# A change to a kernel

A Trainium2 kernel in Tile. Each change is traced through the code before it is run; then its result is given, and at the end why.

## The inputs

From the reference program:

~~~python
D_MODEL = 1024
BATCH = 1
SEQ = 512
DEPTH = 1
D_MIX = D_MODEL
N_MIXERS = 4
GROUP_W = D_MIX // N_MIXERS
HEAD_DIM = 64
N_HEADS_G = GROUP_W // HEAD_DIM
SSD_STATE = 128
SSD_CONV = 4
SSD_CHUNK = 128
RWKV_DECAY_LORA = 32
RWKV_A_LORA = 32
RWKV_GATE_LORA = 64
RWKV_GN_EPS = 64e-5
GLA_DK = GROUP_W // 2
GLA_HEAD_K = GLA_DK // N_HEADS_G
GLA_GATE_LORA = 16
GLA_GATE_TAU = 16.0
GLA_CHUNK = 64
MLSTM_CONV = 4
MLSTM_CHUNK = 64
N_EXPERTS = 32
TOP_K = 4
D_EXPERT = D_MODEL
SWIGLU_LIMIT = 7.0
SWIGLU_ALPHA = 1.702
EXPERT_BLOCK = 128
PLE_DIM = 256
DEEPNORM_ALPHA = (2 * DEPTH) ** 0.25
DEEPNORM_BETA = (8 * DEPTH) ** -0.25
LN_EPS = 1e-5
NORM_EPS = 1e-5
SSD_SPLITS = (GROUP_W, GROUP_W, SSD_STATE, SSD_STATE, N_HEADS_G)
RWKV_SPLITS = (GROUP_W, GROUP_W, GROUP_W, RWKV_DECAY_LORA, RWKV_A_LORA, RWKV_GATE_LORA)
GLA_SPLITS = (GLA_DK, GLA_DK, GROUP_W, GLA_GATE_LORA, GROUP_W)
MLSTM_SPLITS = (GROUP_W, GROUP_W, GROUP_W, N_HEADS_G, N_HEADS_G, GROUP_W)
~~~

The reference program's inputs, by name, type and shape:

~~~text
x: float32 [1, 512, 1024]
p: float32 [1, 1, 512, 256]
w_in: float32 [1, 1024, 3484]
w_out: float32 [1, 1024, 1024]
ln1_g: float32 [1, 1024]
ln1_b: float32 [1, 1024]
ssd_conv_w: float32 [1, 4, 512]
ssd_conv_b: float32 [1, 512]
ssd_a_log: float32 [1, 4]
ssd_dt_bias: float32 [1, 4]
ssd_d: float32 [1, 4]
ssd_norm_g: float32 [1, 256]
rwkv_mu: float32 [1, 896]
rwkv_w0: float32 [1, 256]
rwkv_w_up: float32 [1, 32, 256]
rwkv_a0: float32 [1, 256]
rwkv_a_up: float32 [1, 32, 256]
rwkv_g_up: float32 [1, 64, 256]
rwkv_k_k: float32 [1, 256]
rwkv_k_a: float32 [1, 256]
rwkv_r_k: float32 [1, 4, 64]
rwkv_ln_g: float32 [1, 256]
rwkv_ln_b: float32 [1, 256]
gla_gate_up: float32 [1, 16, 128]
gla_gate_b: float32 [1, 128]
gla_norm_g: float32 [1, 256]
mlstm_conv_w: float32 [1, 4, 512]
mlstm_conv_b: float32 [1, 512]
mlstm_i_b: float32 [1, 4]
mlstm_f_b: float32 [1, 4]
mlstm_norm_g: float32 [1, 256]
router_w: float32 [1, 1024, 32]
router_b: float32 [1, 32]
exp_w_gu: float32 [1, 32, 1024, 2048]
exp_b_gu: float32 [1, 32, 2048]
exp_w_down: float32 [1, 32, 1024, 1024]
exp_b_down: float32 [1, 32, 1024]
ple_gate_w: float32 [1, 1024, 1024]
ple_proj: float32 [1, 256, 1024]
ln2_g: float32 [1, 1024]
ln2_b: float32 [1, 1024]
~~~

## The kernel

This version passes the check below. Parts that the changes do not touch are left out, as marked.

~~~python
import math
from contextlib import ExitStack
import concourse.bass as bass
import concourse.tile as tile
from concourse import mybir
from concourse._compat import with_exitstack
F32 = mybir.dt.float32
F32R = mybir.dt.float32r
BF = mybir.dt.bfloat16
I32 = mybir.dt.int32
U32 = mybir.dt.uint32
AF = mybir.ActivationFunctionType
ALU = mybir.AluOpType
PSUM = bass.MemoryType.PSUM
DRAM = bass.MemoryType.DRAM
ALPHA = 2.0 ** 0.25
T = 512
D = 1024
E = 32
NT = 4
KT = 8
C0 = math.exp(-0.5)
SLOTS = {"rb": 14, "xh": 8, "wr": 2, "wh": 2, "wl": 2, "zb": 4, "zc": 7, "yy": 2, "rc": 4, "rd": 6, "mc": 5, "md": 4}
# ... lines 24 to 31 stand in the diff
          "mq0", "mq1", "mk0", "mk1", "gq", "gk"]
BI = {n: i for i, n in enumerate(BLOCKS)}
GROUPS = ["sz", "go", "mv", "gv", "mo"]
GI = {n: i for i, n in enumerate(GROUPS)}
PV = {}
def _pv(name, n):
    PV[name] = (sum(w for _, w in PV.values()), n)
for _n, _w in (("mu", 7), ("w0", 2), ("a0", 2), ("kk", 2), ("ka", 2), ("rk", 2), ("lng", 2), ("lnb", 2),
               ("scw", 16), ("scb", 4), ("ggb", 1), ("mcw", 16), ("mcb", 4)):
    _pv(_n, _w)
NPV = sum(w for _, w in PV.values())
@with_exitstack
def tile_hybrid_trunk(ctx: ExitStack, tc: tile.TileContext, A, out, dbg=None):
    nc = tc.nc
    v, s, g, pe, sy = nc.vector, nc.scalar, nc.gpsimd, nc.tensor, nc.sync
    const = ctx.enter_context(tc.tile_pool(name="const", bufs=1))
    dram = ctx.enter_context(tc.tile_pool(name="dram", bufs=1, space=DRAM))
    ident = const.tile([128, 128], F32, name="ident")
    g.memset(ident, 1.0)
    g.affine_select(out=ident, in_=ident, compare_op=ALU.is_equal, fill=0.0, base=0,
                    pattern=[[-1, 128]], channel_multiplier=1)
    ones = const.tile([128, 128], F32, name="ones")
    v.memset(ones, 1.0)
    tri = const.tile([128, 128], F32, name="tri")
    g.affine_select(out=tri, in_=ones, compare_op=ALU.is_ge, fill=0.0, base=0,
                    pattern=[[1, 128]], channel_multiplier=-1)
    x1d = dram.tile([T, D], F32, name="x1d")
    accd = dram.tile([T, D], F32, name="accd")
    ovt = dram.tile([128, E + 2], F32, name="ovt")
    ove = dram.tile([128, 1], I32, name="ove")
    R = {
        "rankm": const.tile([128, NT, E], F32, name="rankm"),
        "aux": const.tile([128, NT, E, 5], BF, name="aux"),
# ... lines 65 to 72 stand in the diff
        mixers(tc, nc, A, rbp, dram, mix, ctx, ident, ones, tri, x1d, accd, R, dbg)
    if dbg is not None and "acc" not in dbg:
        return
    moe(ctx, tc, nc, A, ident, rbp, R, x1d, accd, ovt, ove, out, dbg)
def _rsqrt(nc, pool, y, x, scale, eps, name):
    v = nc.vector
    z, a = pool.tile(y.shape, F32, name=name + "z"), pool.tile(y.shape, F32, name=name + "a")
    yi = y.bitcast(I32)
    if y.shape[-1] == 1:
        v.tensor_scalar(z, x, -0.5 * scale, -0.5 * eps, op0=ALU.mult, op1=ALU.add)
        v.tensor_scalar(yi, z.bitcast(I32), 1, None, op0=ALU.arith_shift_right)
        v.tensor_scalar(yi, yi, -1.0, 519526879.0, op0=ALU.mult, op1=ALU.add)
        for _ in range(3):
# ... lines 86 to 88 left out
    v.tensor_scalar(z, x, scale, eps, op0=ALU.mult, op1=ALU.add)
    v.tensor_scalar(yi, z.bitcast(I32), 1, None, op0=ALU.arith_shift_right)
    v.tensor_scalar(yi, yi, -1.0, 1597463007.0, op0=ALU.mult, op1=ALU.add)
    for _ in range(3):
# ... lines 93 to 95 left out
def mixers(tc, nc, A, rbp, dram, mix, ctx, ident, ones, tri, x1d, accd, R, dbg):
    v, s, g, pe, sy = nc.vector, nc.scalar, nc.gpsimd, nc.tensor, nc.sync
    mp = mix.enter_context(tc.tile_pool(name="mp", bufs=1))
    wk = mix.enter_context(tc.tile_pool(name="wk", bufs=1))
    wq = mix.enter_context(tc.tile_pool(name="wq", bufs=1))
    early = ExitStack()
    wrp = ctx.enter_context(tc.tile_pool(name="wrp", bufs=1, side="right"))
    wz = early.enter_context(tc.tile_pool(name="wz", bufs=1, side="right"))
    pg = mix.enter_context(tc.tile_pool(name="pg", bufs=1, space=PSUM))
    def tl(tag, shape, name, dtype=F32):
        return {"rb": rbp, "zb": wz, "zc": wz, "rd": wz, "wr": wrp, "yy": wq, "rc": wq, "mc": wq}.get(tag, wk).tile(shape, dtype, name=name, tag=tag, bufs=SLOTS[tag])
    def ps(tag, name):
        return pg.tile([128, 512], F32, name=name, tag=tag, bufs=BANKS[tag])
    def mm(o, l, r, start=True, stop=True, **kw):
# ... lines 110 to 113 left out
    def split(src, shape, name, hi="wh", lo="wl", raw="wr"):
# ... lines 115 to 124 left out
        for _ in range(n):
# ... lines 126 to 130 left out
    x2 = [split(A["xT"][:, 2 * h:2 * h + 2], W2, f"x{h}", "xh", "xh", "zb") for h in range(4)]
# ... lines 132 to 134 left out
    up = mp.tile([128, 256], F32, name="up")
# ... lines 136 to 195 left out
    def finish_tm(name, k, i, y, tag, pt="m"):
# ... lines 197 to 211 left out
        s.activation(dst, p, AF.Copy, scale=omu[:, i:i + 1])
        v.scalar_tensor_tensor(dst[:, 1:], p[:, :511], P("mu", i), dst[:, 1:], op0=ALU.mult, op1=ALU.add)
    HP = [(j, p, slice(64 * p, 64 * p + 64)) for j in range(2) for p in range(2)]
    def rwkv():
# ... lines 216 to 242 left out
        ep, em, eex = tl("rb", W2, "ep"), tl("rb", W2, "em"), sgw
        s.activation(ep, cs, AF.Exp, scale=-C0 / 2)
        s.activation(em, cs, AF.Exp, scale=C0 / 2)
        s.activation(eex, sgw, AF.Exp, scale=-C0 / 2)
# ... lines 247 to 252 left out
        s.activation(rn, rn, AF.Ln, scale=2.0 ** 20)
        s.activation(rn, rn, AF.Exp, scale=-0.5, bias=kb[:, 0:1])
# ... lines 255 to 305 left out
        g.iota(iu, pattern=[[-1, 16], [1, 32]], base=0, channel_multiplier=0)
# ... lines 307 to 315 left out
        for t_, src in zip(td, (Tx, Tn)):
# ... lines 317 to 340 left out
        SP = mp.tile([128, 2, 64], F32, name="SP")
        def turned(c):
            tk = slice(64 * c, 64 * c + 64)
            KT_, VU = tl("rd", [128, 256], "KT"), tl("rd", [128, 4, 64], "VU")
            p_ = ps("o", "kT")
            for j in range(2):
                pe.transpose(p_[:, 128 * j:128 * j + 128], KB[j][:, c].rearrange("p a b -> p (a b)"), ident)
                pe.transpose(p_[0:64, 256 + 128 * j:384 + 128 * j], rv_[:, j, tk], ident)
            s.activation(KT_, p_[:, 0:256], AF.Copy)
            s.activation(VU[0:64].rearrange("p a b -> p (a b)"), p_[0:64, 256:512], AF.Copy)
            return KT_, VU
        ahead = turned(0)
        for c in range(8):
# ... lines 354 to 370 left out
            pu = ps("r", "U")
# ... lines 372 to 384 left out
            for h in range(4):
                mm(pw[0:64, 64 * h:64 * h + 64], G[i][64:128, cc, h, 0], VU[64:128, h], start=False, stop=(h == 3),
                   skip_group_check=True, tile_position=(64, 0))
# ... lines 388 to 421 left out
        s.activation(t, p, AF.Identity, scale=H(w, 4 * i + 3), bias=H(b, i))
# ... lines 423 to 479 left out
        s.activation(ge, ge, AF.Exp, scale=-1.0)
# ... lines 481 to 484 left out
        s.activation(eq, ge, AF.Exp, scale=1.0 / 16)
        s.activation(ge, ge, AF.Exp, scale=-1.0 / 16)
        Z["la"], Z["ge"], Z["eq"] = la, ge, eq
    def wide(src, name, tag="mc"):
# ... lines 489 to 576 left out
    def mlstm():
        mq, mk, vm = Z["mq"], Z["mk"], Z["mv"]
        csp, Gr, one, nm = (tl("rc", [128, 512], n) for n in ("csp", "Gr", "one", "nm"))
# ... lines 580 to 582 left out
        v.tensor_tensor_scan(nm, one, Gr, 0.0, op0=ALU.mult, op1=ALU.max)
# ... lines 584 to 628 left out
    def gla():
# ... lines 630 to 642 left out
        g.tensor_tensor(c64(kd), c64(ki), elast.to_broadcast([128, 8, 64]), op=ALU.mult)
# ... lines 644 to 651 left out
        for c in range(7):
            i, cp = c // 2, c % 2
            r = slice(64 * cp, 64 * cp + 64)
            for h in range(4):
                mm(pc[cp][32 * h:32 * h + 32, 64 * i:64 * i + 64], kdt[r, i, 32 * h:32 * h + 32],
# ... lines 657 to 661 left out
        for c in range(NT):
            tk = slice(128 * c, 128 * c + 128)
            p = ps("m", "ga")
            for i in range(2):
                mm(p[:, 256 * i:256 * i + 256], ki[:, tk], qb[i][:, :, tk])
            at = tl("mc", [128, 4, 128], "at")
            v.tensor_tensor(at, p.rearrange("p (h t) -> p h t", h=4), mbd[:, None].to_broadcast([128, 4, 128]),
                            op=ALU.mult)
            po = ps("m", "go")
            for h in range(4):
                mm(po[:, 64 * h:64 * h + 64], at[:, h], vg[:, c, 64 * h:64 * h + 64], start=(h == 0), stop=(h == 3),
                   skip_group_check=True)
            for cp in range(2):
# ... lines 675 to 677 left out
                for h in range(4):
                    mm(po[64 * cp:64 * cp + 64, 64 * h:64 * h + 64], qb[h // 2][:, h % 2, t64], gs[:, 2 * c + cp],
                       start=False, skip_group_check=True)
# ... lines 681 to 683 left out
            gr = mp.tile([128, 2, 4], F32, name=f"grs{c}")
            s.activation(sq, po[:, 0:256], AF.Square)
            v.tensor_reduce(gr[:, 0], h64_(sq), axis=mybir.AxisListType.X, op=ALU.add)
            rsqrt(gr[:, 1], gr[:, 0], 1.0 / 64, 1e-5, f"gr{c}")
            v.tensor_tensor(h64_(y), h64_(po[:, 0:256]), gr[:, 1, :, None].to_broadcast([128, 4, 64]), op=ALU.mult)
            g.tensor_mul(y, y, Z["go"][:, c])
        finish_tm("y_gla", 4, NT - 1, y, "xh")
    def biases():
# ... lines 692 to 699 stand in the diff
        v.tensor_copy(trib, tri)
        v.tensor_copy(onb, ones)
        for i in range(NT):
            g.memset(R["auxi"][:, i, 0:1], 128.0 * i - EMPTY)
# ... lines 704 to 709 stand in the diff
            for q in range(3):
                sy.dma_start(b0[32 * q:32 * q + 32], A["bias"][:, cc])
            s.activation(bb, b0, AF.Copy)
            for n in (64, 32):
                g.tensor_sub(b0[0:n], b0[0:n], bb[0:n])
                s.activation(bb[0:n], b0[0:n], AF.Copy)
            sy.dma_start(R["biasd"][:, cc], bb)
    late = dbg is None or "x1" in dbg or "acc" in dbg
    xt, L = [], {}
    def residual():
        for n in ("ln1_g", "ln1_b"):
            L[n] = tl("xh", [128, D], n)
            sy.dma_start(L[n], A[n].to_broadcast([128, D]))
        L["rw"] = tl("mc", [128, KT, E], "rw")
        sy.dma_start(L["rw"], A["rw"])
        L["lgt"] = tl("md", [128, NT, E], "lgt")
        L["rb"] = mp.tile([128, E], F32, name="rb")
        sy.dma_start(L["rb"], A["rb"].to_broadcast([128, E]))
        lnT = mp.tile([128, 2, KT], F32, name="lnT")
        sy.dma_start(lnT, A["lnT"])
        L["rwg"] = tl("md", [128, KT, E], "rwg")
        g.tensor_tensor(L["rwg"], L["rw"], lnT[:, 0, :, None].to_broadcast([128, KT, E]), op=ALU.mult)
        p = ps("m", "fold")
        for k in range(KT):
            mm(p[:, 0:E], lnT[:, 1, k:k + 1].to_broadcast([128, 128]), L["rw"][:, k], start=(k == 0), stop=(k == KT - 1))
        for k in range(KT):
            mm(p[:, E:2 * E], ones, L["rwg"][:, k], start=(k == 0), stop=(k == KT - 1))
        L["rs"] = mp.tile([128, E], F32, name="rsum")
        v.tensor_add(L["rb"], L["rb"], p[:, 0:E])
        s.activation(L["rs"], p[:, E:2 * E], AF.Copy)
        for i in range(NT):
            xt.append(tl("xh", [128, D], f"xt{i}"))
            sy.dma_start(xt[i], A["xt"][:, i])
            s.activation(xt[i], xt[i], AF.Copy, scale=ALPHA)
    def mixed(p, i, kq, w, first, last):
# ... lines 745 to 758 left out
    def raw(look=False):
        n = R["n"]
        if n < len(seq) + OPT["ex"]:
            tag = (seq[:-2] + ["pp"] * OPT["ex"] + seq[-2:])[n]
        else:
            tag = seq[(n - OPT["ex"]) % len(seq)]
# ... lines 765 to 768 left out
        return R["pools"][tag].tile([128, D], F32, name="w", tag=tag, bufs=room[tag])
    def ahead(n):
        for _ in range(n):
            R["taken"].append(raw(look=True))
            w = raw()
            sy.dma_start(w, A["we"][0, len(R["pre"])])
            R["pre"].append(w)
    R["pre"], R["raw"], R["n"], R["at"], R["taken"] = [], raw, 0, {}, []
    R["peek"] = lambda: raw(look=True)
    def outproj():
        for h in range(2):
            banks = {}
            for n, kqs in enumerate(((2, 1), (0,))):
                w = [wout(h, kq) for kq in kqs]
                ahead(OPT["pf"].get((n, h), 0))
                for i in reversed(range(NT)):
                    if n == 0:
                        banks[i] = ps("pr"[i % 2], "mix")
                    for kq, u in zip(kqs, w):
                        mixed(banks[i], i, kq, u, kq == 2, kq == 0 and not (h == 1 and OPT["hold"]))
                    if n == 1 and not (h == 1 and OPT["hold"]):
                        added(banks[i], i, h)
        return banks
    mx = R["mx"]
    mi = mp.tile([128, NT, 8], U32, name="mi")
    st = mp.tile([128, NT, 2], F32, name="st")
    ag = mp.tile([128, NT, 2], F32, name="ag")
# ... lines 796 to 802 stand in the diff
                p = banks[i]
                mixed(p, i, 3, w3[h], False, True)
            else:
                p = ps("m" if OPT["hold"] else "pr"[(i + h) % 2], "mix")
                mixed(p, i, 3, w3[h], True, True)
            added(p, i, h, st[:, i, h:h + 1])
        v.tensor_scalar(ag[:, i, 0:1], st[:, i, 0:1], st[:, i, 1:2], -1.0 / D, op0=ALU.add, op1=ALU.mult)
        s.activation(mp.tile([128, D], BF, name="dev", tag="SS"), xt[i], AF.Square, bias=ag[:, i, 0:1], accum_out=ag[:, i, 1:2])
        rsqrt(rs[:, i, 0:1], ag[:, i, 1:2], 1.0 / D, 1e-5, f"ln{i}")
    def apply1(i):
        for h in range(2):
            y, hs = xt[i][:, 512 * h:512 * h + 512], slice(512 * h, 512 * h + 512)
            ln = OPT["lnt"][i][h]
# ... lines 816 to 818 left out
            else:
                if ln == "a":
                    v.tensor_mul(rs[:, i, 1:2], ag[:, i, 0:1], rs[:, i, 0:1])
                    s.activation(y, y, AF.Identity, scale=rs[:, i, 0:1], bias=rs[:, i, 1:2])
# ... lines 823 to 826 left out
        L["x", i] = (s if OPT["xq"] else sy).dma_start(x1d[128 * i:128 * i + 128], xt[i]).ins
        if i and OPT["aq"] == 0:
            (s if OPT["xq"] else sy).dma_start(accd[128 * i:128 * i + 128], xt[i])
        if dbg is not None and "acc" not in dbg:
            sy.dma_start(dbg["x1"][128 * i:128 * i + 128], xt[i])
    def router(i):
        lgt, oh = L["lgt"], R["oh"]
        xT = tl("xh", [128, KT, 128], "xT")
        for h in range(2):
            p = ps("m", "x1T")
            for k in range(4):
                pe.transpose(p[:, 128 * k:128 * k + 128], xt[i][:, 512 * h + 128 * k:512 * h + 128 * k + 128], ident)
            s.activation(flat(xT[:, 4 * h:4 * h + 4]), p, AF.Copy)
# ... lines 840 to 848 left out
        with nc.allow_low_precision(reason="sums of one 1 and three 0"):
# ... lines 850 to 861 left out
    def qk():
        for nm, i in (("mq", 0), ("mk", 2)):
            Z[nm] = tl("rb", W2, nm)
            for j in range(2):
                conv(f"{nm}{j}", "mcw", "mcb", i + j, Z[nm][:, j])
    def mvs():
        Z["mv"] = mp.tile([128, NT, 4, 65], F32, name="mv")
        g.memset(Z["mv"][:, :, :, 64:65], 1.0)
        for i, p in enumerate(projt("mv")):
            s.activation(Z["mv"][:, i, :, 0:64], h64_(p), AF.Copy)
    todo = {"S": small, "A": xs, "B": bc, "Z": lambda: group("sz", "silu"), "D": ssd, "I": biases, "g": go,
            "v": lambda: group("gv", "value"), "L": gla, "q": qk, "m": mvs, "o": lambda: group("mo", "tanh", "rb"),
            "M": mlstm}
    for c in OPT["order"]:
        todo[c]()
    early.close()
    R["bp"] = ctx.enter_context(tc.tile_pool(name="bp", bufs=1, side="right"))
    R["bias"] = R["bp"].tile([96, 3 * D], BF, name="bias")
    R["ring2"] = ctx.enter_context(tc.tile_pool(name="ring2", bufs=RING2, side="right"))
    R["pools"] = {"rb": rbp, "wr": wrp, "r2": R["ring2"]}
    if late:
# ... lines 883 to 885 left out
        ahead(OPT["pf"].get(3, 0))
        sy.dma_start(R["bias"], R["biasd"])
    if not late:
        return
    for i in reversed(range(NT)):
        norm1(i)
        if OPT["ap"] == 1 and i < NT - 1:
            apply1(i + 1)
        router(i)
        if OPT["ap"] == 0:
            apply1(i)
    for i in {0: (), 1: (0,), 2: (3, 2, 1, 0), 3: (0, 3, 2, 1)}[OPT["ap"]]:
        apply1(i)
    if OPT["aq"] >= 2:
# ... lines 900 to 919 stand in the diff
    dp = ctx.enter_context(tc.tile_pool(name="dp", bufs=2))
    R["pools"]["r3"] = ctx.enter_context(tc.tile_pool(name="ring3", bufs=RING3))
    tp = ctx.enter_context(tc.tile_pool(name="tp", bufs=1))
    R["pools"]["pp"] = tp
    ppt = []
# ... lines 925 to 974 stand in the diff
        for q in range(2):
            g.tensor_copy(R["aux"][:, :, :, q], R["auxi"][:, :, q:q + 1].to_broadcast([128, NT, E]))
        for q in range(2, 5):
            v.tensor_copy(R["aux"][:, :, :, q], gw)
# ... lines 979 to 997 stand in the diff
            return True
        tag, n = R["peek"]()
        old = waits.get((tag, n))
# ... lines 1001 to 1007 stand in the diff
    srcs = []
# ... lines 1009 to 1015 stand in the diff
        waits[tag, n] = i
    def pump():
        while len(ring) < len(srcs) and unit(None, srcs[len(ring)]):
            pass
    for i in range(len(srcs)):
        kept[i] = False
    def used(i):
        kept[i] = True
        pump()
    def turned(sources, name):
        p = bank("tr", "tr")
        out = []
        for n, src in enumerate(sources):
# ... lines 1029 to 1053 stand in the diff
                used(base(e) + 2 * k + 1)
    def down(p, e, hT, ks, last):
        m = None
        for k in ks:
            for c in range(4):
                w = ring[base(e) + 16 + k][:, 256 * c:256 * c + 256]
                m = ordered(pe.matmul(p[32 * c:32 * c + 32, 0:256], hT[:, k % 2, 32 * (k // 2):32 * (k // 2) + 32], w,
                                      start=False, stop=(k == KT - 1), tile_position=(0, 32 * c)))
            if last:
                used(base(e) + 16 + k)
        return m
    def swiglu(p):
        a, b, c = (dp.tile([128, 256], F32, name=n, tag=n, bufs=AB) for n in "abc")
        v.tensor_scalar(a, p[:, 0:256], 7.0, None, op0=ALU.min)
        s.activation(c, a, AF.Sigmoid, scale=1.702)
        v.tensor_scalar(b, p[:, 256:512], 7.0, -7.0, op0=ALU.min, op1=ALU.max)
        v.scalar_tensor_tensor(b, b, 1.0, a, op0=ALU.add, op1=ALU.mult)
        v.tensor_mul(b, b, c)
# ... lines 1072 to 1079 stand in the diff
        at = base(OPT["em"]) - 3
        pT, *pw = ring[at:at + 3]
        for i in range(NT):
            ppt.append(tp.tile([128, D], F32, name=f"pp{i}", tag="pp", bufs=NT))
            tk = slice(128 * i, 128 * i + 128)
            for h in range(2):
                p = bank("gu", "emb")
                n = slice(512 * h, 512 * h + 512)
                for k in range(2):
                    ordered(pe.matmul(p, pT[:, 512 * k:512 * k + 512][:, tk], pw[k][:, n], start=(k == 0), stop=(k == 1)))
                s.activation(ppt[i][:, n], p, AF.Copy)
        for i in range(3):
# ... lines 1092 to 1099 stand in the diff
        v.tensor_tensor_scan(f2(pos), on, f2(fl), 0.0, op0=ALU.mult, op1=ALU.add)
        tot = ep.tile([128, 1], I32, name="otot")
        v.tensor_copy(tot, pos[:, 3, E - 1:E])
        v.tensor_scalar(pos, pos, R["row"], -1.0, op0=ALU.subtract, op1=ALU.add)
        v.scalar_tensor_tensor(M, pos, 0.0, fl, op0=ALU.is_equal, op1=ALU.mult)
        tab = ep.tile([128, E + 2], F32, name="otab")
        v.tensor_add(tab[:, 0:E], M[:, 0], M[:, 1])
# ... lines 1107 to 1116 stand in the diff
        sy.dma_start(ovt, tab)
        sy.dma_start(ove, ei)
        row = ep.tile([1, 128], I32, name="orow")
        sy.dma_start(row, ove.rearrange("p o -> o p"))
        return tot, row
    def overflow(then):
        with tc.tile_pool(name="ov", bufs=1) as ov:
            n = nc.values_load(tot[0:1, 0:1], min_val=0, max_val=24)
            with tc.For_i(0, n, 1) as j:
                e = nc.values_load(row[0:1, bass.ds(j, 1)], engines=[mybir.EngineType.SP], min_val=0, max_val=E - 1)
                tab = ov.tile([128, E + 2], F32, name="tab")
                sy.dma_start(tab, ovt[bass.ds(j, 1)].to_broadcast([128, E + 2]))
                w32 = ov.tile([128, NT, E], F32, name="w32")
                rk = ov.tile([128, NT, 4], F32, name="rk")
                oneh = tab[:, None, 0:E].to_broadcast([128, NT, E])
                v.tensor_tensor(w32, R["rankm"], oneh, op=ALU.mult)
                v.tensor_reduce(rk[:, :, 0], w32, axis=mybir.AxisListType.X, op=ALU.add)
                v.tensor_scalar(rk[:, :, 0], rk[:, :, 0], tab[:, E:E + 1], None, op0=ALU.subtract)
                for q in range(3):
                    v.tensor_tensor(w32, R["aux"][:, :, :, 2 + q], oneh, op=ALU.mult)
                    v.tensor_reduce(rk[:, :, 1 + q], w32, axis=mybir.AxisListType.X, op=ALU.add)
                ax = ov.tile([128, NT, 5], BF, name="ax")
                v.tensor_copy(ax[:, :, 0:2], R["auxi"])
                v.tensor_copy(ax[:, :, 2:5], rk[:, :, 1:4])
                pt = ov.tile([128, NT, 128], BF, name="pt")
                p = bank("tr", "tr")
                for i in range(NT):
                    v.tensor_scalar(pt[:, i], R["iota"], rk[:, i, 0:1], None, op0=ALU.is_equal)
                    pe.matmul(p[:, 0:5], pt[:, i], ax[:, i], start=(i == 0), stop=(i == NT - 1))
                d = ov.tile([128, 8], F32, name="d")
                gi_ = ov.tile([128, 1], I32, name="gi")
                v.tensor_copy(d[:, 0:5], p[:, 0:5])
                v.scalar_tensor_tensor(gi_, d[:, 0:1], EMPTY, d[:, 1:2], op0=ALU.add, op1=ALU.add)
                v.tensor_add(d[:, 3:4], d[:, 2:3], d[:, 3:4])
                v.tensor_add(d[:, 3:4], d[:, 3:4], d[:, 4:5])
                def big(name):
                    return ring2.tile([128, D], F32, name=name, tag="r2", bufs=RING2)
                x = big("x")
                g.memset(x, 0.0)
                g.indirect_dma_start(out=x, out_offset=None, in_=x1d,
                                     in_offset=bass.IndirectOffsetOnAxis(ap=gi_, axis=0),
                                     bounds_check=T - 1, oob_is_err=False)
                def turn_(src, n, name):
                    t = big(name).rearrange("p (k t) -> p k t", t=128)
                    for h in range(n // 4):
                        p = bank("tr", "tr")
                        for k in range(4):
                            pe.transpose(p[:, 128 * k:128 * k + 128], src[:, 512 * h + 128 * k:512 * h + 128 * k + 128],
                                         ident)
                        v.tensor_copy(t[:, 4 * h:4 * h + 4].rearrange("p a b -> p (a b)"), p)
                    return t
                def product(ps, xT, units, view, o):
                    for k in range(KT):
                        wt = big("wt")
                        sy.dma_start(wt[:, None], A["we"][bass.ds(e, 1), units[k]].rearrange("o p n -> p o n"))
                        for i in range(2):
                            pe.matmul(ps[i], xT[:, k], view(wt, i), start=(k == 0), stop=(k == KT - 1))
                    bb = big("bb")
                    sy.dma_start(bb, A["bias"][bass.ds(e, 1), o:o + D].to_broadcast([128, D]))
# ... lines 1176 to 1181 left out
                xT = turn_(x, KT, "xT")
                act = big("act")
                for h in range(2):
                    ps = [bank("gu", f"gu{i}") for i in range(2)]
                    gl = product(ps, xT, range(h, 16, 2), gl_, D * h)
# ... lines 1187 to 1189 left out
                    s.activation(hs_, a, AF.Sigmoid, scale=1.702)
                    v.tensor_scalar(b, b, 7.0, -7.0, op0=ALU.min, op1=ALU.max)
                    v.scalar_tensor_tensor(b, b, 1.0, a, op0=ALU.add, op1=ALU.mult)
                    v.tensor_mul(hs_, hs_, b)
                hT = turn_(act, KT, "hT")
                ps = [bank("dn", f"dn{i}") for i in range(2)]
                y = product(ps, hT, range(16, 24), dn_, 2 * D)
                v.tensor_scalar(y, y, d[:, 3:4], None, op0=ALU.mult)
                g.indirect_dma_start(out=accd, out_offset=bass.IndirectOffsetOnAxis(ap=gi_, axis=0),
                                     in_=y, in_offset=None, compute_op=ALU.add, bounds_check=T - 1, oob_is_err=False)
                then()
# ... lines 1201 to 1251 stand in the diff
        turn[0] += 1
        w = ring2.tile([128, D], F32, name="w", tag="r2", bufs=RING2)
        q.dma_start(w, src)
        hi, lo = (pools[i][0].tile([128, D], F32R, name=x, tag=pools[i][1], bufs=pools[i][2]) for i, x in enumerate(("wh", "wl")))
        s.activation(hi, w, AF.Copy)
        (g if turn[0] % 8 in OPT['pt'] else v).tensor_sub(lo, w, hi.bitcast(F32))
        return hi, lo
    r3 = R["pools"]["r3"]
    def transposed(src):
        hi, lo = (r3.tile([128, KT, 128], F32R, name="h" + x, tag="r3", bufs=RING3) for x in "hl")
        for h in range(2):
            p = bank("tr", "tr")
            for k in range(4):
                pe.transpose(p[:, 128 * k:128 * k + 128], src[:, 512 * h + 128 * k:512 * h + 128 * k + 128], ident)
            p = p.rearrange("p (k t) -> p k t", t=128)
            s.activation(hi[:, 4 * h:4 * h + 4], p, AF.Copy, scale=ALPHA)
            v.scalar_tensor_tensor(lo[:, 4 * h:4 * h + 4], p, ALPHA, hi[:, 4 * h:4 * h + 4].bitcast(F32), op0=ALU.mult,
                                   op1=ALU.subtract)
        return hi, lo
    with tc.issue_after(last), tc.issue_after(put_):
        wg = [weights(A["pgw"][k], ((rbp, "rb", SLOTS["rb"]),) * 2 if k < SLOTS["rb"] // 2 else ((r3, "r3", RING3),) * 2,
                      q=sy if k < OPT["wk"] else g) for k in range(KT)]
    tl = ctx.enter_context(tc.tile_pool(name="tl", bufs=1))
    l2 = []
    def finish():
        hs = []
        for i in range(NT):
            hs.append(ring2.tile([128, D], F32, name=f"h{i}", tag="r2", bufs=RING2))
            for n in (slice(0, 512), slice(512, D)):
                hl = sy.dma_start(hs[i][:, n], accd[128 * i:128 * i + 128, n]).ins
            if dbg is not None and "acc" in dbg:
                sy.dma_start(dbg["acc"][128 * i:128 * i + 128], hs[i])
        if not l2:
            l2.extend(xp.tile([128, D], F32, name=n, tag=f"xg{i}") for i, n in enumerate(("l2g", "l2b")))
            for t_, n in zip(l2, ("ln2_g", "ln2_b")):
                with tc.issue_after(hl):
                    sy.dma_start(t_, A[n].to_broadcast([128, D]))
        for i in range(NT):
            hT = transposed(hs[i])
# ... lines 1291 to 1323 left out
def _lay_out(inp, experts=True):
# ... lines 1325 to 1369 left out
    if experts:
        gu = a["exp_w_gu"][0].reshape(E, KT, 128, 2, 2, 2, 256).transpose(0, 1, 4, 2, 5, 3, 6).reshape(E, 16, 128, D)
# ... lines 1372 to 1376 left out
def kernel(**inputs):
# ... lines 1378 to 1383 left out
    arrays, A = {}, {}
    for name, a in _lay_out({n: inputs[n] for n in _INS}).items():
        arrays[f"in_{name}_dram"] = a
        A[name] = nc.dram_tensor(f"in_{name}_dram", a.shape, _mybir.dt.from_np(a.dtype), kind="ExternalInput").ap()
    outs = []
    for i, (shape, dtype) in enumerate(_OUTS):
        dt = _mybir.dt.from_np(_np.dtype(dtype))
        outs.append(nc.dram_tensor(f"out_{i}_dram", shape, dt, kind="ExternalOutput").ap())
# ... lines 1392 to 1395 left out
~~~

## The check

Each version is built for the chip and then run in the instruction-level simulator with its race detector on. The run must end, and the outputs must be finite and agree with the reference within bounds. A version can fail by a data race, a semaphore race, a deadlock, NaN or inf, wrong values, a read of memory that it has not written, or a refusal by the build. The simulator fills memory that was never written with NaN and refuses most reads of bytes that still belong to an earlier tile. Tile gives a tile its slot at its first write; tiles of one tag take their slots in the order in which the code first writes them, while other ready work may be reordered; a deadlock over slots is found when the kernel is built.

## Change 1, to the kernel above

~~~diff
--- before.py
+++ after.py
@@ -24,8 +24,10 @@
 BANKS = {"r": 2, "o": 1, "p": 2, "m": 3}
 RING2 = 8
 RING3, XG, AB = 8, 2, 2
-CAP = 96
-NS = CAP // 32
+NS = 3
+BIG = 18
+TURN = [0, 1] + sorted(range(2, 32), key=lambda r: (r - 1.5) / (BIG - 2) if r < BIG else (r - BIG + 0.7) / (32 - BIG))
+GROUPS_OF = [NS if r < BIG else NS - 1 for r in range(32)]
 OPT = {"conv": ("sx0",), "lnt": ("vv","va","aa","va"), "lov": ("zb",), "pl": (0,5,8,13,16,21), "pt": (), "em": 20, "wk": 6, "ml": 0, "hold": 0, "gm": (0,), "pe": 0, "order": "SABZDIgvLqmoM", "wm": (10,8,0), "bn": (), "ad": (), "rb": (2,0,3), "pf": {(0,1):15}, "ex": 4, "xq": 1, "aq": 1,  "ap": 2, "t1": (8,8), "pa": 1,  "op": ((2,1),(0,))}
 EMPTY = 4096.0
 BLOCKS = ["lora", "rk0", "rk1", "rr0", "rr1", "rv0", "rv1", "small", "sx0", "sx1", "sB", "sC",
@@ -65,8 +67,9 @@
         "cnt": const.tile([128, E], F32, name="cnt"),
         "biasd": dram.tile([96, 3 * D], BF, name="biasd"),
         "sel": const.tile([96, E], BF, name="sel"),
-        "iota": const.tile([128, 128], BF, name="iota"), "iota3": const.tile([128, NS, 4, 32], BF, name="iota3"),
-        "row": const.tile([128, 1], F32, name="row"), "auxi": const.tile([128, NT, 2], BF, name="auxi"), "mx": const.tile([128, NT, 8], F32, name="mx"), "oh": const.tile([128, NT, 4, E], BF, name="oh"),
+        "iota": const.tile([128, 128], BF, name="iota"), "iotas": {NS: const.tile([128, 4, 32 * NS], BF, name="iotas")},
+        "row": const.tile([128, 1], F32, name="row"), "own": const.tile([96, 1], F32, name="own"),
+        "e32": const.tile([128, E], F32, name="e32"), "onb": const.tile([128, 128], BF, name="onb"), "trib": const.tile([128, 128], BF, name="trib"), "auxi": const.tile([128, NT, 2], BF, name="auxi"), "mx": const.tile([128, NT, 8], F32, name="mx"), "oh": const.tile([128, NT, 4, E], BF, name="oh"),
     }
     rbp = ctx.enter_context(tc.tile_pool(name="rbp", bufs=1, side="right"))
     with ExitStack() as mix:
@@ -692,8 +695,7 @@
         it = tl("md", [128, 128], "it", I32)
         g.iota(it, pattern=[[1, 128]], base=1, channel_multiplier=0)
         v.tensor_copy(R["iota"], it)
-        for c in range(4):
-            v.tensor_copy(R["iota3"][:, :, c], R["iota"][:, 0:CAP].rearrange("p (s t) -> p s t", t=32))
+        v.tensor_copy(R["iotas"][NS], R["iota"][:, None, 0:32 * NS].to_broadcast([128, 4, 32 * NS]))
         v.tensor_scalar(i32f, it[:, 0:E], -1.0, None, op0=ALU.add)
         g.iota(it[:, 0:1], pattern=[[1, 1]], base=0, channel_multiplier=1)
         v.tensor_copy(R["row"], it[:, 0:1])
@@ -704,6 +706,8 @@
         g.tensor_copy(R["auxi"][:, :, 1:2], R["row"][:, :, None].to_broadcast([128, NT, 1]))
         for q in range(3):
             v.tensor_copy(R["sel"][32 * q:32 * q + 32], ident[32 * q:32 * q + 32, 32 * q:32 * q + 32])
+            v.tensor_scalar(R["own"][32 * q:32 * q + 32], R["row"][32 * q:32 * q + 32], 32.0 * q, None, op0=ALU.subtract)
+        v.tensor_copy(R["e32"], i32f)
         for c in range(6):
             cc = slice(512 * c, 512 * c + 512)
             b0, bb = tl("mc", [96, 512], "b0"), tl("md", [96, 512], "bb", BF)
@@ -796,7 +800,7 @@
     rs = mp.tile([128, NT, 2], F32, name="rs")
     mskb = mp.tile([128, NT, E], BF, name="mskb")
     i32f = mp.tile([128, E], F32, name="i32f")
-    trib, onb = mp.tile([128, 128], BF, name="trib"), mp.tile([128, 128], BF, name="onb")
+    trib, onb = R["trib"], R["onb"]
     def norm1(i):
         for h in range(2):
             if h == 1 and OPT["hold"]:
@@ -900,20 +904,23 @@
         with tc.issue_after(L["x", 0]):
             for i in reversed(range(OPT["aq"] - 2, NT)):
                 s.dma_start(accd[128 * i:128 * i + 128], xt[i])
-    p = ps("r", "rank")
+    ranked(nc, R, ps("r", "rank"), mskb)
+def ranked(nc, R, p, mskb, order=lambda m: m):
+    mm = lambda o, l, r, start, stop: order(nc.tensor.matmul(o, l, r, start=start, stop=stop))
+    onb, trib = R["onb"], R["trib"]
     for i in range(NT):
         for k in range(i):
             mm(p[:, E * i:E * i + E], onb, mskb[:, k], start=(k == 0), stop=False)
         mm(p[:, E * i:E * i + E], trib, mskb[:, i], start=(i == 0), stop=True)
     for k in range(NT):
         mm(p[:, 128:128 + E], onb, mskb[:, k], start=(k == 0), stop=(k == NT - 1))
-    v.tensor_tensor(R["rankm"].rearrange("p a b -> p (a b)"), p[:, 0:NT * E], mskb.rearrange("p a b -> p (a b)"), op=ALU.mult)
-    v.tensor_copy(R["cnt"], p[:, 128:128 + E])
+    nc.vector.tensor_tensor(R["rankm"].rearrange("p a b -> p (a b)"), p[:, 0:NT * E], mskb.rearrange("p a b -> p (a b)"), op=ALU.mult)
+    nc.vector.tensor_copy(R["cnt"], p[:, 128:128 + E])
 def moe(ctx, tc, nc, A, ident, rbp, R, x1d, accd, ovt, ove, out, dbg):
     v, s, g, pe, sy = nc.vector, nc.scalar, nc.gpsimd, nc.tensor, nc.sync
     ring2, bias = R["ring2"], R["bias"]
     xp = ctx.enter_context(tc.tile_pool(name="xp", bufs=1))
-    xg = [xp.tile([128, NS, 256], F32, name=f"xg{i}", tag=f"xg{i}") for i in range(XG)]
+    xg = [xp.tile([128, D], F32, name=f"xg{i}", tag=f"xg{i}") for i in range(XG)]
     g.memset(xg[0], 0.0)
     ep = ctx.enter_context(tc.tile_pool(name="ep", bufs=1))
     hp = ctx.enter_context(tc.tile_pool(name="hp", bufs=1))
@@ -925,50 +932,96 @@
     pp = ctx.enter_context(tc.tile_pool(name="pp", bufs=1, space=PSUM))
     def bank(tag, name):
         return pp.tile([128, 512], F32, name=name, tag=tag, bufs={"tr": 2, "gu": 3, "dn": 3}[tag])
-    x1q, accq = (t.rearrange("t (c n) -> (t c) n", c=4) for t in (x1d, accd))
+    accq = accd.rearrange("t (c n) -> (t c) n", c=4)
+    ixt = ep.tile([96, E], I32, name="ixt")
     ixs = ep.tile([128, E, NS], I32, name="ixs")
     gate = ep.tile([128, E, NS], F32, name="gate")
     off = ep.tile([128, 1], F32, name="off")
     for c in range(4):
         g.memset(off[32 * c:32 * c + 32], 4 * EMPTY + c)
     def onehots(e, pool):
-        pt = pool.tile([128, NT, NS, 128], BF, name="pt")
+        n = GROUPS_OF[e]
+        pt = pool.tile([128, NT, 128 * NS], BF, name="pt")
         for i in range(NT):
-            v.tensor_scalar(pt[:, i].rearrange("p s c -> p (s c)"), R["iota3"].rearrange("p s c t -> p (s c t)"),
+            v.tensor_scalar(pt[:, i, 0:128 * n], R["iotas"][n].rearrange("p c t -> p (c t)"),
                             R["rankm"][:, i, e:e + 1], None, op0=ALU.is_equal)
         return pt
-    def place(e, src):
-        t = dp.tile([128, NS], F32, name="tok")
-        v.tensor_add(t, src[:, :, 0], src[:, :, 1])
-        return v.tensor_scalar(ixs[:, e], t, 4.0, off, op0=ALU.mult, op1=ALU.add)
-    def picked(pt, rhs, n):
+    def picked(e, pt, rhs, n, tokens, quarters):
         p = bank("tr", "tr")
-        m = None
-        for s_ in range(NS):
+        ns, m = GROUPS_OF[e], None
+        if tokens:
             for i in range(NT):
-                m = ordered(pe.matmul(p[:, 8 * s_:8 * s_ + n], pt[:, i, s_], rhs(i), start=(s_ == 0 and i == 0),
-                                      stop=(s_ == NS - 1 and i == NT - 1), skip_group_check=True))
-        d = dp.tile([128, NS, 5], F32, name="d")
-        v.tensor_copy(d[:, :, 0:n], p[:, 0:8 * NS].rearrange("p (a b) -> p a b", b=8)[:, :, 0:n])
-        return m, d
+                m = ordered(pe.matmul(p[0:32 * ns, 32:34], pt[:, i, 0:32 * ns], rhs(i)[:, 0:2], start=(i == 0), stop=(i == NT - 1),
+                                      skip_group_check=True))
+        if quarters:
+            for s_ in range(ns):
+                for i in range(NT):
+                    m = ordered(pe.matmul(p[:, 8 * s_:8 * s_ + n], pt[:, i, s_:128 * ns:ns], rhs(i), start=(not tokens and s_ == 0 and i == 0),
+                                          stop=(s_ == ns - 1 and i == NT - 1), skip_group_check=True))
+        x = None
+        if tokens:
+            t = dp.tile([96, 1], F32, name="tokn")
+            v.tensor_scalar(t[0:32 * ns], p[0:32 * ns, 33:34], EMPTY, None, op0=ALU.add)
+            x = v.tensor_tensor(ixt[0:32 * ns, e:e + 1], p[0:32 * ns, 32:33], t[0:32 * ns], op=ALU.add)
+        if quarters:
+            d = dp.tile([128, NS, 5], F32, name="d")
+            v.tensor_copy(d[:, 0:ns, 0:n], p[:, 0:8 * ns].rearrange("p (a b) -> p a b", b=8)[:, :, 0:n])
+            t = dp.tile([128, NS], F32, name="tok")
+            v.tensor_add(t[:, 0:ns], d[:, 0:ns, 0], d[:, 0:ns, 1])
+            v.tensor_scalar(ixs[:, e, 0:ns], t[:, 0:ns], 4.0, off, op0=ALU.mult, op1=ALU.add)
+            t = dp.tile([128, NS], F32, name="gsum")
+            v.tensor_add(t[:, 0:ns], d[:, 0:ns, 2], d[:, 0:ns, 3])
+            v.tensor_add(gate[:, e, 0:ns], t[:, 0:ns], d[:, 0:ns, 4])
+        return m, x
     state = {"pin": False}
     def ordered(m):
         if state["pin"]:
             tc.keep_in_program_order(m)
         return m
     def first():
-        m, d = picked(onehots(0, ep), lambda i: R["auxi"][:, i], 2)
-        x = place(0, d)
+        m, x = picked(0, onehots(0, dp), lambda i: R["auxi"][:, i], 2, True, False)
         return m.ins, x.ins, load(0)
+    eid, eii = ep.tile([128, E], F32, name="eid"), ep.tile([128, E], I32, name="eii")
+    sel2, marks = ep.tile([96, E], BF, name="sel2"), ep.tile([128, NT, E], BF, name="marks")
+    def listed():
+        n = 32 * (NS - 1)
+        R["iotas"][NS - 1] = ep.tile([128, 4, n], BF, name="iotas2")
+        g.tensor_copy(R["iotas"][NS - 1], R["iota"][:, None, 0:n].to_broadcast([128, 4, n]))
+        e32, add = R["e32"], dict(axis=mybir.AxisListType.X, op=ALU.add)
+        row = lambda t: t[:, None].to_broadcast([128, E, E])
+        col = lambda t: t[:, :, None].to_broadcast([128, E, E])
+        R["oh2"] = ep.tile([128, NT, 4, E], BF, name="oh2")
+        key, pos, pk = (ep.tile([128, n], F32, name=x) for n, x in ((E, "key"), (E, "pos"), (4 * NT, "pk")))
+        v.scalar_tensor_tensor(key, R["cnt"], 32.0, e32, op0=ALU.mult, op1=ALU.subtract)
+        for e in range(2):
+            v.memset(key[:, e:e + 1], 1e6 - 1e5 * e)
+        big = lambda: dp.tile([128, E, E], BF, name="big", bufs=1)
+        t = big()
+        v.tensor_tensor(t, row(key), col(key), op=ALU.is_gt)
+        v.tensor_reduce(pos, t, **add)
+        oh = R["oh"].rearrange("p i a e -> p (i a) e")
+        t = big()[:, 0:4 * NT]
+        v.tensor_tensor(t, oh, pos[:, None].to_broadcast([128, 4 * NT, E]), op=ALU.mult)
+        v.tensor_reduce(pk, t, **add)
+        v.tensor_tensor(R["oh2"].rearrange("p i a e -> p (i a) e"), e32[:, None].to_broadcast([128, 4 * NT, E]),
+                        pk[:, :, None].to_broadcast([128, 4 * NT, E]), op=ALU.is_equal)
+        with nc.allow_low_precision(reason="sums of one 1 and three 0"):
+            v.tensor_reduce(marks, R["oh2"].rearrange("p i a e -> p i e a"), **add)
+        t = big()
+        v.tensor_tensor(t, row(pos), col(e32), op=ALU.is_equal)
+        v.tensor_tensor(t, t, row(e32), op=ALU.mult)
+        v.tensor_reduce(eid, t, **add)
+        v.tensor_copy(eii, eid)
+        return v.tensor_scalar(sel2, eid[0:96], R["own"], None, op0=ALU.is_equal)
     def gates():
-        mx, oh = R["mx"], R["oh"]
+        mx, oh = R["mx"], R["oh2"]
         gt, gs = ep.tile([128, NT, 4], F32, name="gt"), ep.tile([128, NT], F32, name="gs")
         v.tensor_tensor(gt, mx[:, :, 0:4], mx[:, :, 0:1].to_broadcast([128, NT, 4]), op=ALU.subtract)
         s.activation(gt, gt, AF.Exp)
         v.tensor_reduce(gs, gt, axis=mybir.AxisListType.X, op=ALU.add)
         v.reciprocal(gs, gs)
         v.scalar_tensor_tensor(gt, gt, 1.0 / ALPHA, gs[:, :, None].to_broadcast([128, NT, 4]), op0=ALU.mult, op1=ALU.mult)
-        og = dp.tile([128, NT, 4, E], F32, name="og", bufs=1)
+        og = dp.tile([128, NT, 4, E], F32, name="big", bufs=1)
         v.tensor_tensor(og, oh, gt[:, :, :, None].to_broadcast([128, NT, 4, E]), op=ALU.mult)
         gw = ep.tile([128, NT, E], F32, name="gw")
         v.tensor_reduce(gw, og.rearrange("p t a e -> p t e a"), axis=mybir.AxisListType.X, op=ALU.add)
@@ -979,19 +1032,13 @@
             if q < 4:
                 v.tensor_sub(gw, gw, R["aux"][:, :, :, q])
     def dispatch(e):
-        _, d = picked(onehots(e, dp), lambda i: R["aux"][:, i, e], 5)
-        if e:
-            place(e, d)
-        t = dp.tile([128, NS], F32, name="gsum")
-        v.tensor_add(t, d[:, :, 2], d[:, :, 3])
-        v.tensor_add(gate[:, e], t, d[:, :, 4])
+        picked(e, onehots(e, dp), lambda i: R["aux"][:, i, e], 5, e > 0, True)
     def load(e):
-        for s_ in range(NS):
-            last = g.indirect_dma_start(out=xg[e % XG][:, s_], out_offset=None, in_=x1q,
-                                        in_offset=bass.IndirectOffsetOnAxis(ap=ixs[:, e, s_:s_ + 1], axis=0),
-                                        bounds_check=4 * T - 1, oob_is_err=False).ins
-        return last
-    ring, kept, waits = [], {}, {}
+        n = 32 * GROUPS_OF[e]
+        return g.indirect_dma_start(out=xg[TURN.index(e) % XG][0:n], out_offset=None, in_=x1d,
+                                    in_offset=bass.IndirectOffsetOnAxis(ap=ixt[0:n, e:e + 1], axis=0),
+                                    bounds_check=T - 1, oob_is_err=False).ins
+    ring, kept, waits, place = [], {}, {}, {}
     def unit(tag_of, src):
         if R["pre"]:
             ring.append(R["pre"].pop(0))
@@ -1001,7 +1048,13 @@
         if old is not None and not kept[old]:
             return False
         w = R["raw"]()
-        sy.dma_start(w, src)
+        if isinstance(src, tuple):
+            j, u = src
+            if j not in place:
+                place[j] = nc.values_load(eii[0:1, TURN[j]:TURN[j] + 1], engines=[mybir.EngineType.SP], min_val=0, max_val=E - 1)
+            sy.dma_start(w[:, None], A["we"][bass.ds(place[j], 1), u].rearrange("o p n -> p o n"))
+        else:
+            sy.dma_start(w, src)
         waits[tag, n] = len(ring)
         ring.append(w)
         return True
@@ -1009,7 +1062,7 @@
     for e in range(E):
         if e == OPT["em"]:
             srcs += [A["pT"], A["pproj"][0], A["pproj"][1]]
-        srcs += [A["we"][e, u] for u in range(24)]
+        srcs += [A["we"][e, u] if e < 2 else (e, u) for u in range(24)]
     base = lambda e: 24 * e + (3 if e >= OPT["em"] else 0)
     npre = len(R["pre"])
     for i, (tag, n) in enumerate(R["taken"]):
@@ -1029,25 +1082,33 @@
             for j in range(2):
                 ordered(pe.transpose(p[:, 256 * n + 128 * j:256 * n + 128 * j + 128], src[:, 128 * j:128 * j + 128], ident))
         for n, nm in enumerate(name):
-            t = hp.tile([128, 2, 128], F32, name=nm, tag=nm[0], bufs=2 * NS)
+            t = hp.tile([128, 2, 128], F32, name=nm, tag="h", bufs=2 * NS)
             s.activation(t.rearrange("p a b -> p (a b)"), p[:, 256 * n:256 * n + 256], AF.Copy)
             out.append(t)
         return out
-    def xq(e, s_):
-        return xg[e % XG][:, s_]
+    def tokens(j):
+        n = 32 * GROUPS_OF[TURN[j]]
+        t = hp.tile([128, KT, 96], F32, name="x", tag="x", bufs=2)
+        for h in range(2):
+            p = bank("tr", "tr")
+            for k in range(4):
+                c = 512 * h + 128 * k
+                ordered(pe.transpose(p[:, n * k:n * k + n], xg[j % XG][0:n, c:c + 128], ident[0:n, 0:n]))
+            s.activation(t[:, 4 * h:4 * h + 4, 0:n], p[:, 0:4 * n].rearrange("p (k n) -> p k n", k=4), AF.Copy)
+        return t
     def opened(e, tag, o, w):
         p = bank(tag, tag)
-        sel = R["sel"][:, e:e + 1].to_broadcast([96, 32])
+        sel = (R["sel"] if e < 2 else sel2)[:, TURN[e]:TURN[e] + 1].to_broadcast([96, 32])
         for c in range(4):
             with tc.issue_after(mm0) if e == 0 else ExitStack():
                 ordered(pe.matmul(p[32 * c:32 * c + 32, 0:w], sel, bias[:, o + w * c:o + w * c + w], start=True, stop=False,
                                   tile_position=(0, 32 * c)))
         return p
-    def up(p, e, xT, ks, last):
+    def up(p, e, xT, g_, ks, last):
         for k in ks:
             for c in range(4):
                 w = ring[base(e) + 2 * k + c // 2][:, 512 * (c % 2):512 * (c % 2) + 512]
-                ordered(pe.matmul(p[32 * c:32 * c + 32], xT[:, k % 2, 32 * (k // 2):32 * (k // 2) + 32], w,
+                ordered(pe.matmul(p[32 * c:32 * c + 32], xT[:, k, g_:32 * GROUPS_OF[TURN[e]]:GROUPS_OF[TURN[e]]], w,
                                   start=False, stop=(k == KT - 1), tile_position=(0, 32 * c)))
             if last:
                 used(base(e) + 2 * k)
@@ -1072,8 +1133,9 @@
         return b
     def put(e, s_, p):
         y = dp.tile([128, 256], F32, name="y", bufs=4)
-        last = s.activation(y, p[:, 0:256], AF.Copy, scale=gate[:, e, s_:s_ + 1]).ins
-        return last, g.indirect_dma_start(out=accq, out_offset=bass.IndirectOffsetOnAxis(ap=ixs[:, e, s_:s_ + 1], axis=0),
+        r = TURN[e]
+        last = s.activation(y, p[:, 0:256], AF.Copy, scale=gate[:, r, s_:s_ + 1]).ins
+        return last, g.indirect_dma_start(out=accq, out_offset=bass.IndirectOffsetOnAxis(ap=ixs[:, r, s_:s_ + 1], axis=0),
                                           in_=y, in_offset=None, compute_op=ALU.add, bounds_check=4 * T - 1,
                                           oob_is_err=False).ins
     def embed():
@@ -1092,8 +1154,12 @@
             used(at + i)
     def blocks():
         fl, pos, M = (ep.tile([128, 4, E], F32, name=n) for n in ("ofl", "opos", "oM"))
+        cap, over = (ep.tile([128, E], F32, name=n) for n in ("ocap", "over"))
+        v.memset(cap[:, 0:BIG], 32.0 * NS)
+        v.memset(cap[:, BIG:E], 32.0 * NS - 32)
+        v.tensor_sub(over, R["cnt"], cap)
         for b in range(4):
-            v.tensor_scalar(fl[:, b], R["cnt"], 128.0 * b + CAP, None, op0=ALU.is_gt)
+            v.tensor_scalar(fl[:, b], over, 128.0 * b, None, op0=ALU.is_gt)
         f2 = lambda t: t.rearrange("p a b -> p (a b)")
         on = ep.tile([128, 4 * E], F32, name="oon")
         v.memset(on, 1.0)
@@ -1107,10 +1173,10 @@
         for b in range(2, 4):
             v.tensor_add(tab[:, 0:E], tab[:, 0:E], M[:, b])
         for b in range(4):
-            v.tensor_scalar(M[:, b], M[:, b], 128.0 * b + CAP, None, op0=ALU.mult)
+            v.scalar_tensor_tensor(M[:, b], cap, 128.0 * b, M[:, b], op0=ALU.add, op1=ALU.mult)
         v.tensor_reduce(tab[:, E:E + 1], f2(M), axis=mybir.AxisListType.X, op=ALU.add)
-        idx = ep.tile([128, E], F32, name="oidx")
-        v.scalar_tensor_tensor(idx, R["iota"][:, 0:E], -1.0, tab[:, 0:E], op0=ALU.add, op1=ALU.mult)
+        idx = M[:, 0]
+        v.tensor_mul(idx, eid, tab[:, 0:E])
         v.tensor_reduce(tab[:, E + 1:E + 2], idx, axis=mybir.AxisListType.X, op=ALU.add)
         ei = ep.tile([128, 1], I32, name="oei")
         v.tensor_copy(ei, tab[:, E + 1:E + 2])
@@ -1201,51 +1267,56 @@
     mm0, ix0, ld0 = first()
     pump()
     state["pin"] = True
-    xT = turned([xq(0, 0), xq(0, 1)], ["x0", "x1"]) + turned([xq(0, 2)], ["x2"])
+    xT = tokens(0)
     with tc.issue_after(ix0), tc.issue_after(ld0):
-        n = T if OPT["aq"] == 1 else 128 if OPT["aq"] == 0 else 128 * (OPT["aq"] - 2)
-        if n:
-            g.dma_start(accd[0:n], x1d[0:n])
+        g.dma_start(accd, x1d)
         for t in xg[1:]:
             g.memset(t, 0.0)
-        gates()
-    for e in range(E):
-        more = e + 1 < E
-        pu = opened(e, "gu", 0, 512)
-        up(pu, e, xT[0], range(KT), False)
-        h0 = swiglu(pu)
-        pu = opened(e, "gu", 0, 512)
-        up(pu, e, xT[1], range(KT), False)
-        h1 = swiglu(pu)
-        if e == 0:
-            dispatch(0)
-            dispatch(1)
-            load(1)
+        listed()
+    for j in range(E):
+        r, more = TURN[j], j + 1 < E
+        ns = GROUPS_OF[r]
+        act, hT, nxt = [], [], None
+        def upper(g_):
+            pu = opened(j, "gu", 0, 512)
+            last = g_ == ns - 1
+            if last:
+                up(pu, j, xT, g_, range(4), True)
+                hT.extend(turned(act, ["h"] * len(act)))
+                up(pu, j, xT, g_, range(4, KT), True)
+            else:
+                up(pu, j, xT, g_, range(KT), False)
+            act.append(swiglu(pu))
+        upper(0)
+        if j == 0:
+            ranked(nc, R, bank("tr", "tr"), marks, ordered)
+            gates()
+        if ns > 2:
+            upper(1)
+        if j == 0:
+            dispatch(TURN[0])
+            dispatch(TURN[1])
+            load(TURN[1])
             tot, row = blocks()
-        if e + 2 < E:
-            dispatch(e + 2)
-        if e and e + 1 < E:
-            load(e + 1)
-        pu = opened(e, "gu", 0, 512)
-        up(pu, e, xT[2], range(4), True)
-        hT = turned([h0, h1], ["h0", "h1"])
-        up(pu, e, xT[2], range(4, KT), True)
-        h2 = swiglu(pu)
-        if e == OPT["em"]:
+        if j + 2 < E:
+            dispatch(TURN[j + 2])
+        if j and more:
+            load(TURN[j + 1])
+        upper(ns - 1)
+        if j == OPT["em"]:
             embed()
-        pd = [opened(e, "dn", 2048, 256) for _ in range(2)]
-        down(pd[0], e, hT[0], range(KT), False)
-        put(e, 0, pd[0])
-        down(pd[1], e, hT[1], range(4), False)
-        nxt = turned([xq(e + 1, 0), xq(e + 1, 1)], ["x0", "x1"]) if more else []
-        t = turned([h2] + [xq(e + 1, 2)] * more, ["h2", "x2"][:1 + more])
-        hT += t[:1]
-        xT = nxt + t[1:]
-        down(pd[1], e, hT[1], range(4, KT), False)
-        put(e, 1, pd[1])
-        pd.append(opened(e, "dn", 2048, 256))
-        down(pd[2], e, hT[2], range(KT), True)
-        last, put_ = put(e, 2, pd[2])
+        for g_ in range(ns):
+            pd = opened(j, "dn", 2048, 256)
+            if g_ == ns - 2:
+                down(pd, j, hT[g_], range(5), False)
+                hT += turned(act[-1:], ["h"])
+                if more:
+                    nxt = tokens(j + 1)
+                down(pd, j, hT[g_], range(5, KT), False)
+            else:
+                down(pd, j, hT[g_], range(KT), g_ == ns - 1)
+            last, put_ = put(j, g_, pd)
+        xT = nxt
     state["pin"] = False
     turn = [0]
     def weights(src, pools, q=sy):
~~~

### Trace

1. The diff, in order.
- Constants: `CAP` goes; `BIG = 18`, `TURN`, `GROUPS_OF` (3 groups for ranks below 18, else 2).
- `const`: `iotas`, `own`, `e32`, `onb`, `trib`; `iota3` goes.
- `biases`: fills `iotas[3]`, `own`, `e32`.
- `trib, onb` now come from `R`; `ranked` becomes a function writing `rankm`, `cnt`.
- `xg` becomes [128, D], one token per row.
- `onehots`, `picked`, `first`, `listed`, `gates`, `dispatch`, `load`: rank order; tiles `ixt`, `eid`, `eii`, `sel2`, `marks`, `oh2`; tag `big`; bank tag `tr`.
- `unit`, `srcs`: weights fetched by an expert number from a register.
- `turned` uses tag `h`; `tokens` transposes whole rows; `opened`, `up`, `put` go by rank.
- `blocks`: capacity per rank.
- Main loop: 2 or 3 groups per turn.

2. `TURN`. Keys: rank 2 gives 0.031, rank 18 gives 0.7/14 = 0.05, rank 17 gives 0.969, rank 31 gives 0.979. So TURN begins 0, 1, 2, 18 and ends 17, 31. All ranks occur once. GROUPS_OF is 3, 3, 3, 2 and finally 3, 2.

3. New const names. `own` is `row - 32q` on quadrant q, written after `R["row"]`. `e32` copies `i32f`, 0..31. `sel2` marks `eid == own` in each of three quadrants, the same shape as `sel`. All are written before their readers.

4. Is the ranking right? `key = 32*cnt - e`, at most 16384, distinct; experts 0 and 1 get 1e6 and 9e5. `t[a,b] = key[b] > key[a]` sums to the rank `pos[a]`. `eid[a]` sums b where `pos[b] == a`. Values up to 31 are exact in bf16. `marks` is reduced inside `allow_low_precision`. Rank 0 is expert 0, so `first()` on the old `rankm` agrees with the new one.

5. Tag `big`: bf16 32*32*2 = 2048 B, `og` 4*4*32*4 = 2048 B, one slot. Each tile's last reader precedes the next tile's first write in the code (reduce to `pos`, reduce to `pk`, reduce to `eid`, then `og`). No cycle.

6. Can `pump()` reach a tuple source before `eii` exists? Tuples start at index 48. The printed slots are rb 14, wr 2, r2 8, r3 8, plus 4 `pp`: 36. Reuse requires `kept[old]`, and `used` is first called in `upper(ns - 1)` of turn 0, after `listed()`. The full `seq` is not printed, but 36 < 48 leaves room. The DMA form is the one in `overflow`.

7. Slot mapping. `pt` column c*32n + t is token slot t. `pt[:, i, s_:128*ns:ns]` puts slot s + ns*q at partition 32c + q. `up` takes `xT[:, k, g_:32*ns:ns]`, slot g + ns*q. They agree for ns = 3 (96 columns) and ns = 2 (64).

8. `tokens`: input [n,128], identity [n,n], output columns n*k to n*k+n. For n = 96 the last is 288:384, inside 512. Rows beyond n of `xg` are unread; unfilled rows are zero from the memset or finite older rows, with gate 0. `x` takes 8*96*4*2 = 6144 B, equal to the six 1024 B tiles before.

9. Main loop, ns = 3: `upper(0)`, `upper(1)`, `upper(2)` with two acts turned; down g=0 full; g=1 splits, adds hT[2], makes `nxt`; g=2 releases. ns = 2: one act turned, g=0 splits and adds hT[1], g=1 releases. Six `h` slots suffice. The last turn has `more` false.

10. `blocks`: `over > 128b` equals `cnt > 128b + cap`; M becomes (cap + 128b)*M; `idx = M[:, 0]` is overwritten only after the reduce into `tab`. `overflow` then uses the rank one-hot with `rankm` and `aux`, both by rank, and the expert number from `eid`. Consistent.

11. PSUM bits in `picked`. With `tokens` and `quarters` both true, the only start is on `p[0:32 * ns, 32:34]`. The quarter matmuls write all 128 partitions with `start=(not tokens and ...)`, that is False. The Trainium skill's PSUM page says a first matmul clears bits over the bank times the quadrants it writes: for M = 96, partitions 0-95; for M = 64, 0-63. Are partitions 96-127 clear at columns 0-20 for another reason?

12. Steady state, j ≥ 1. `tr` tiles in order: turned, turned, tokens h=0, tokens h=1, dispatch. With alternating banks the dispatch follows a token bank, whose last transpose at 288:384 or 192:256, if it carries a start (helper not printed), clears the other columns. Then the quarters overwrite first. Sound under that reading.

13. Turn 0 is different. `tr` order: first, tokens, tokens, `ranked`, then `dispatch(TURN[0])`, `dispatch(TURN[1])`, and at once `dispatch(TURN[2])`; `load` and `blocks` take no bank. `ranked` ends with a start at 128:160, leaving 0:128 clear. `dispatch(0)` has tokens False and a full start; it leaves bits set at columns 0-4, 8-12, 16-20 in all quadrants. `dispatch(1)`, in the other bank, finds clear bits in quadrant 3 and comes out right.

14. `dispatch(2)` then takes a bank last written by a dispatch. With two `tr` banks and three dispatches in a row, some tokens-true dispatch must reuse one on any slot choice. Its start at `p[0:96, 32:34]` leaves quadrant 3 untouched, so its first quarter matmul adds to the earlier dispatch's values on partitions 96-127.

15. Effect when rank 2 follows rank 0: where both slots are filled, `tok` = tA + tB - 8192, and `ixs` = 4(tA + tB) - 32768 + 16384 + 3, negative, at most -12293: not the right row of `accq`. Where only rank 0 fills the slot, `ixs` names rank 0's token with rank 0's gate, so a wrong row product is added. `ixt` stays right, being in cleared quadrants. Columns 768-1023 of rank 2's contribution are lost or misplaced in the slots that both fill. Everything stays finite.

16. Could this show as a stale read instead? The adding matmul combines with an earlier tile's bytes, so a refusal is conceivable; wrong numbers are what the written-bits give.

17. Space: `ep` loses the 3072 B `pt` and `oidx`, and gains oh2 1024, iotas2 512, marks 256 and several 128 B tiles, near 2.8 KB; `const` gains about 0.7 KB. The total cannot be formed from the printed lines, and growth is small.

18. Weighing: ranking, slot mapping, dynamic weights and group counts close. The missing clear in quadrant 3 at turn 0 is present on every slot choice and damages up to about a quarter of one large expert's output. The forecast is wrong values, with doubt only about how widely the simulator's start clears.

Verdict before the run: it gives wrong values (chance of passing: 36 in 100).

### Result

The version read memory that it had not written, or went out of bounds.

~~~text
RuntimeError: Attempt to read data for psum tensor tr_4186 (id: 200) accessed memory that's potentially conflicting with
  - tr_4088 (line 934, id: 198)
~~~

## Trying a fix

Step 14's bank reuse, with step 16's refusal: `tr_4186` (id 200) fits `dispatch(TURN[2])` and `tr_4088` (id 198) `dispatch(TURN[0])`. Quadrant 3 needs a covering start; issuing the 128-partition quarters first clears it, and tokens then need none. No other printed group shares this slip.

~~~diff
--- before.py
+++ after.py
@@ -950,13 +950,13 @@
         p = bank("tr", "tr")
         ns, m = GROUPS_OF[e], None
-        if tokens:
-            for i in range(NT):
-                m = ordered(pe.matmul(p[0:32 * ns, 32:34], pt[:, i, 0:32 * ns], rhs(i)[:, 0:2], start=(i == 0), stop=(i == NT - 1),
-                                      skip_group_check=True))
         if quarters:
             for s_ in range(ns):
                 for i in range(NT):
-                    m = ordered(pe.matmul(p[:, 8 * s_:8 * s_ + n], pt[:, i, s_:128 * ns:ns], rhs(i), start=(not tokens and s_ == 0 and i == 0),
+                    m = ordered(pe.matmul(p[:, 8 * s_:8 * s_ + n], pt[:, i, s_:128 * ns:ns], rhs(i), start=(s_ == 0 and i == 0),
                                           stop=(s_ == ns - 1 and i == NT - 1), skip_group_check=True))
+        if tokens:
+            for i in range(NT):
+                m = ordered(pe.matmul(p[0:32 * ns, 32:34], pt[:, i, 0:32 * ns], rhs(i)[:, 0:2], start=(not quarters and i == 0),
+                                      stop=(i == NT - 1), skip_group_check=True))
         x = None
         if tokens:
~~~

The first quarter matmul now starts on all 128 partitions, so every column's bit is clear, and later columns, 32:34 included, overwrite at their first write and add afterwards. `first()` still starts its own token group. Matmul counts and tile sizes stay the same. The remaining risk is a second fault beyond turn 0 that the refusal hid, such as one in the register-addressed weights or the ranked overflow table; the traced paths close. Chance of passing: 85 in 100.

The patched version passed the check.

The patched version passed, so the swap is enough for the check; it was not run on a chip. The patch cures the fault: the first matmul in the bank now spans every partition that later ones write without a start. No part of the change is lost. In a dispatch with `tokens` true, the token matmuls now stand behind the quarter matmuls in program order. The single hunk was tested by itself.

## Why change 1 failed

The Trainium skill's PSUM page gives the rule: a start clears the bits of the whole bank, but only in the quadrants that its matmul writes, and a matmul without start adds wherever a bit is still set. Before the change the bank's start was the first matmul of `picked`, on all 128 partitions, so the later columns had clear bits at their first write. A chip would be harmed, since by the same page it adds silently, giving wrong indices and gates; not run.

The trace in hindsight. Steps 11, 13 and 14 reached the cause; step 16 leaned to the wrong failure. It said "a refusal is conceivable; wrong numbers are what the written-bits give". That describes a chip. The stated check follows the written-bits and also refuses a read of bytes that still belong to an earlier tile, and an accumulating matmul reads its destination. Step 14 had already shown `dispatch(2)` adding to another tile's values, so the refusal comes before any output is compared. Step 18 placed its doubt in how widely a start clears and did not return to this.

Step 17 does not mention `xg`: each tile grows from 3 * 256 * 4 = 3072 B to 1024 * 4 = 4096 B, but its slot does not, since `l2g` and `l2b` share its tags at 1024 * 4 B. Space did not decide the case, as the patched version keeps these tiles and passed.

To carry over. When matmul groups of different partition extents share a PSUM bank, check every quadrant that a write without start touches: either a start of the same tile has first covered all the partitions that the write touches there, or the bits of the written columns must be known to be clear there, or, where no matmul of the tile has a start in that quadrant, the tile's part of it has been memset to 0.0 first. If an uncovered quadrant without such a memset still has set bits from an earlier tile in those columns, expect this check to refuse the accumulation as a read before any values are compared.
